# A change to a kernel

A Trainium2 kernel in raw Bass. Each change is traced through the code before it is run; then its result is given, and at the end why.

## The inputs

From the reference program:

~~~python
D_MODEL = 1024
BATCH = 1
SEQ = 512
DEPTH = 2
BLOCK = 128
EPS = 1e-6
HEAD_DIM = 64
SB_HEADS = 8
SW_HEADS = 8
SW_KV_HEADS = 2
SW_GROUP = SW_HEADS // SW_KV_HEADS
WINDOW = 128
SB_WIDTH = SB_HEADS * HEAD_DIM
SW_Q_WIDTH = SW_HEADS * HEAD_DIM
SW_KV_WIDTH = SW_KV_HEADS * HEAD_DIM
EVEN_SPLITS = [SB_WIDTH, SB_WIDTH, SB_WIDTH, SW_Q_WIDTH, SW_KV_WIDTH, SW_KV_WIDTH]
EVEN_IN_WIDTH = sum(EVEN_SPLITS)
EVEN_OUT_WIDTH = SB_WIDTH + SW_Q_WIDTH
REL_BUCKETS = 32
REL_MAX_DIST = 128
MLA_HEADS = 16
MLA_NOPE_DIM = 64
MLA_ROPE_DIM = 32
MLA_V_DIM = 64
MLA_Q_RANK = 384
MLA_KV_RANK = 256
MLA_DOWN_WIDTH = MLA_Q_RANK + MLA_KV_RANK + MLA_ROPE_DIM
ROPE_THETA = 10000.0
FFN_HIDDEN = -(-8 * D_MODEL // (3 * 256)) * 256
N_EVEN = (DEPTH + 1) // 2
N_ODD = DEPTH // 2
F32 = jnp.float32
DEPTH_2 = 1
MIX_DIM = D_MODEL
RWKV_HEADS = 8
RWKV_HEAD_DIM = 64
RWKV_DIM = RWKV_HEADS * RWKV_HEAD_DIM
LORA_W = 64
LORA_A = 64
LORA_G = 128
DIFF_HEADS = 4
DIFF_HEAD_DIM = 64
Q_BLOCK = 128
def setup_inputs(seed=0):
    out = dict(first_inputs(seed))
    for name, value in second_inputs(seed + 1).items():
        if name != "x":
            out[name + "_2"] = value
    return out
def setup_inputs(seed=0):
    import zlib
    import numpy as np
    out = dict(_drawn_inputs(seed))
    spreads = {}
    factors = {'even_sinks': 2.958,
     'mla_q_norm': 8.0,
     'mla_kv_norm': 7.014,
     'k_k_2': 8.0,
     'ln_x_b_2': 5.959,
     'lambda_q1_2': 4.301,
     'lambda_k1_2': 4.157,
     'lambda_q2_2': 5.789,
     'conv_b_2': 3.486}
    for name, (base, spread) in spreads.items():
        noise = np.random.default_rng([zlib.crc32(name.encode()), seed]).standard_normal(out[name].shape)
        drawn = base * np.exp(spread * noise) if base else spread * noise
        out[name] = __import__('jax').numpy.asarray(drawn.astype(out[name].dtype))
    for name, factor in factors.items():
        out[name] = (out[name] * factor).astype(out[name].dtype)
    return out
~~~

## The kernel

This version passes the check below. Parts that the changes do not touch are left out, as marked.

~~~python
from contextlib import ExitStack
import math
import numpy as np
import concourse.bass as bass
from concourse import mybir
F32 = mybir.dt.float32
F32R = mybir.dt.float32r
BF16 = mybir.dt.bfloat16
I32 = mybir.dt.int32
ACT = mybir.ActivationFunctionType
ALU = mybir.AluOpType
AX = mybir.AxisListType
P = 128
SEQ = 512
# ... lines 15 to 137 left out
def build(nc, d, out, scratch, stages):
# ... lines 139 to 142 left out
    for n, (name, tiles) in enumerate(NORMS):
# ... lines 144 to 155 left out
    with ExitStack() as ctx:
        def sb(name, shape, dt=F32):
            return ctx.enter_context(nc.sbuf_tensor(name, shape, dt))
        def sem(name):
            return ctx.enter_context(nc.semaphore(name))
        bank = [ctx.enter_context(nc.psum_tensor(f"bank{i}", [P, 512], F32)) for i in range(8)]
        nconst = d["const_cols"].shape[1]
        con = sb("con", [P, nconst])
        X = sb("X", [P, KT, SEQ])
# ... lines 165 to 210 left out
        turned = sem("turned")
# ... lines 212 to 234 left out
        norm_lo = sem("norm_lo")
        xh_free = sem("xh_free")
        first_normed = sem("first_normed")
        normed_out = sem("normed_out")
        scaled_out = sem("scaled_out")
        out_mean = sem("out_mean")
        out_added = sem("out_added")
        lin_ready = sem("lin_ready")
        lin_act = sem("lin_act")
        lin_free = sem("lin_free")
        g_ready = sem("g_ready")
        u_ready = sem("u_ready")
        g_out = sem("g_out")
        u_out = sem("u_out")
        silu_done = sem("silu_done")
        hid_done = sem("hid_done")
        hs_hi = sem("hs_hi")
        hs_lo = sem("hs_lo")
        down_ready = sem("down_ready")
        down_added = sem("down_added")
        cv_act = sem("cv_act")
        cv_one = sem("cv_one")
        cv_done = sem("cv_done")
        wn_s = sem("wn_s")
        wn_m = sem("wn_m")
        wn_p = sem("wn_p")
        wn_t = sem("wn_t")
        wn_pt = sem("wn_pt")
# ... lines 263 to 268 stand in the diff
        at_w = sem("at_w")
        at_t = sem("at_t")
        at_pt = sem("at_pt")
        at_o = sem("at_o")
        at_on = sem("at_on")
        ot_ready = sem("ot_ready")
        ot_turned = sem("ot_turned")
        ot_hi = sem("ot_hi")
        ot_lo = sem("ot_lo")
        sb_z = sem("sb_z")
        sb_ln = sem("sb_ln")
        sb_sp = sem("sb_sp")
        keys_zeroed = sem("keys_zeroed")
        sb_sum = sem("sb_sum")
        sb_w = sem("sb_w")
        sb_o = sem("sb_o")
        sb_ohi = sem("sb_ohi")
        sb_olo = sem("sb_olo")
        pos_loaded = sem("pos_loaded")
        rope_arg = sem("rope_arg")
        rope_ready = sem("rope_ready")
        rope_done = sem("rope_done")
        alibi_loaded = sem("alibi_loaded")
        lam_prod = sem("lam_prod")
        lam_exp = sem("lam_exp")
        sub_sum = sem("sub_sum")
        sub_rstd = sem("sub_rstd")
        krope_ready = sem("krope_ready")
# ... lines 297 to 367 left out
        qTb = region(4 * SEQ, 4, SEQ)
        kTb = region(2 * SEQ, 2, SEQ)
        vb = region(ST * P, ST, P)
        otok_e = region(ST * 512, ST, 512)
        winbias = region(8 * 256, 8, 256)
# ... lines 373 to 375 left out
        SBL = [region(1280) for _ in range(3)] + [otok_e.rearrange("p a b -> p (a b)")[:, 0:1280]]
        Pw = arena[:, base0:base0 + 4 * 516].rearrange("p (a k s) -> p a k s", a=4, k=2)
        Sw = arena[:, sb_at:sb_at + 2 * 516].rearrange("p (a k s) -> p a k s", a=2, k=2)
        PTw = arena[:, sb_at + 3072:sb_at + 3072 + 4 * 512].rearrange("p (a b) -> p a b", b=512)
# ... lines 380 to 452 left out
        S = region(512, 2, 4, CH)
# ... lines 454 to 583 left out
                        n_used += 1
                        read.append((w_used, n_used))
                    else:
                        read.append((down_ready, down_base[ffn_name] + KT))
                else:
                    n = tiles[stage][i] if stage in tiles else per_unit.get(stage, 2)
                    n_lin += n
                    if n:
                        read.append((lin_ready, n_lin))
                    else:
                        n_used += 1
                        read.append((w_used, n_used))
            return read
        read_of = units_read()
        used_base = {ffn_name: read_of[first[ffn_name + "_down"]][1] - 1 for ffn_name in hid_base}
        def tok_units(stage):
            return [u for u in range(NU) if units[u][0] == stage]
        def latent_pair(pp):
            if pp == 3:
                return pair_hi, pair_lo
            slot = 5 + pp if pp < 3 else pp - 4
            return XH[:, slot, :], XL[:, slot, :]
        LATENT_OUT = (4, 5, 6, 7, 3, 0, 1, 2)
        SCORE = (0, 1, 2, 7)
        def banded_keys(n):
            pair, i = divmod(n, 4)
            tiles = min(i + 1, 2)
# ... lines 611 to 621 stand in the diff
            return 64 * (h % 2)
        def side(h):
            return slice(CH * h, CH * (h + 1))
        def quarter(q):
            return slice(BL * q, BL * (q + 1))
        def pairs(x):
            return x.rearrange("p (a b) -> p a b", a=4)
        def compact(b, at=0):
            return pairs(bank[b][:, at:at + 4 * CH])
        def feature_blocks(x):
            return x.rearrange("p (a b) -> p a b", b=P)
        def token_major(half, t):
            return X[:, 4 * half:4 * half + 4, P * t:P * (t + 1)]
        def XT(c):
            return XTbd[c // 4][:, 4 * (c % 4):4 * (c % 4) + 4, :]
        inv = nc.dram_tensor("inverse_blocks", (3, P, BL * BL), F32, kind="Internal").ap()
        VAR, GATE = (4, 5), (6, 7)
        CENTRE = (4, 5, 7, 4)
        ABANK = (7, 5, 7, 6)
# ... lines 641 to 647 stand in the diff
        SBPIECE = (((1, 512, 512), (2, 1024, 256)), ((0, 0, 512),))
        SBOUT = (7, 3)
        KVB = (3, 7)
        block = ctx.enter_context(nc.Block())
        @block.sync
        def _(sp):
            sp.dma_start(con[:, 0:2 * P], d["const_cols"][:, 0:2 * P]).then_inc(setup_loaded, 16)
            sp.dma_start(vrow[:, :, :], d["vec_rows"].rearrange("(a p) n -> p a n", p=P)).then_inc(setup_loaded, 16)
            def load(slot, src):
                kt, n = src.shape[1], src.shape[2]
                dst = w_raw[:, slot, 0:kt * n].rearrange("p (t n) -> p t n", n=n)
                sp.dma_start(dst, src).then_inc(w_loaded[slot], 16)
            def load_plain(u):
                if u >= 2:
                    sp.wait_ge(w_lo_ready, u - 1)
                load(u % 2, units[u][1])
            def by_block(i):
                return inv[i].rearrange("(n q) (r j) -> q r n j", q=4, j=BL)
            def inverse_blocks():
                sp.wait_ge(rw_ak, 4)
                for q in range(4):
                    sp.dma_start(by_block(0)[q], Ak[quarter(q), :, quarter(q % 2)]).then_inc(inv_out, 16)
                sp.wait_ge(inv_out, 64)
                sp.dma_start(Asub.rearrange("p a b -> p (a b)"), inv[0]).then_inc(inv_in, 16)
                sp.wait_ge(inv_solved, 1)
                sp.dma_start(inv[1], XTs.rearrange("p a b -> p (a b)")).then_inc(inv_in, 16)
                sp.wait_ge(inv_solved, 2)
# ... lines 675 to 733 left out
        def _(pool):
            links = [0]
            def link(ins):
                links[0] += 1
                ins.then_inc(pool_link, 1)
                pool.wait_ge(pool_link, links[0])
            def sum_squares(name):
                for k in range(tiles_of[name] - (name == "post")):
# ... lines 742 to 748 left out
                    else:
                        pool.wait_ge(sq_used, summed(j))
                        pool.tensor_tensor(sq_acc, sq_acc, squares[:, j % 3, :], ALU.add).then_inc(sq_used, 1)
# ... lines 752 to 754 left out
            pool.wait_ge(turned, 9)
# ... lines 756 to 767 left out
            for n in range(16):
                lo = 256 - P * banded_keys(n)[2]
# ... lines 770 to 773 left out
            for s in stages:
# ... lines 775 to 781 left out
                if s == "ffn2":
# ... lines 783 to 787 left out
                    for t in range(ST):
                        for n in range(2 if t < ST - 1 else 1):
                            o = feature_blocks(fin[:, t, 512 * n:512 * (n + 1)])
                            pool.wait_ge(scaled_out, KT + 2 * t + n + 1)
                            pool.tensor_tensor(o, o, token_major(n, t), ALU.add).then_inc(out_added, 1)
                if s == "mla":
# ... lines 794 to 797 left out
                    for half in range(2):
                        for h in range(8):
# ... lines 800 to 802 left out
                            pool.tensor_tensor(qc[64:96, h, :], qc[64:96, h, :], rtmp[64:96, h % 2, :],
                                               ALU.add).then_inc(rope_done, 1)
                if s == "mix2":
# ... lines 806 to 829 left out
                    for s in range(BL - 1):
# ... lines 831 to 836 left out
                        last = pool.tensor_tensor(to, to, fresh, ALU.subtract)
                        if s < BL - 2:
                            link(last)
                    last.then_inc(inv_solved, 1)
# ... lines 841 to 861 left out
                    def inner_rows(first, last):
                        for h in range(2):
                            m = pool.tensor_copy(Aq[quarter(2 * h), 4 * first:4 * last, :],
                                                 Ak[quarter(2 * h), 4 * first:4 * last, quarter(1)])
# ... lines 866 to 879 left out
        def _(act):
            links = [0]
            def link(ins):
                links[0] += 1
                ins.then_inc(act_link, 1)
                act.wait_ge(act_link, links[0])
            def exp_and_log():
                act.preload_act_table_set("natural_log_exp_and_others")
            def split(u):
# ... lines 889 to 893 left out
                for to, frm in split_pieces(u, w_raw, w_hi):
                    last = act.activation(to, frm, ACT.Copy)
                last.then_inc(w_hi_ready, 1)
# ... lines 897 to 921 left out
            def turned_kept(k):
                act.wait_ge(turned, 10 + k + 1)
# ... lines 924 to 933 left out
            def attention(name, between=lambda n: None):
                A = ATT[name]
                groups, g0, h0 = A["list"], A["g0"], A["h0"]
                def evacuate(n):
                    g = g0 + n
                    h, gi, tiles = groups[n]
                    lo, hi = tiles[0][3], tiles[-1][3] + P * tiles[-1][2]
                    act.wait_ge(at_t, g + 1)
                    if g >= 2:
                        act.wait_ge(at_o, g - 1)
                    act.activation(PTb[:, g % 2, lo:hi], bank[3 + g % 2][:, lo:hi], ACT.Copy).then_inc(at_pt, 1)
                for n, (h, gi, tiles) in enumerate(groups):
# ... lines 946 to 952 left out
                    for i, k0, nk, c in tiles:
                        last = act.activation(Pb[:, g % 3, c:c + P * nk], src[:, c:c + P * nk], ACT.Exp,
# ... lines 955 to 957 left out
                    last.then_inc(at_p, 1)
                    between(n)
                    if n >= 1:
                        evacuate(n - 1)
                evacuate(len(groups) - 1)
            def latent_attention(half):
                A = ATT[f"mla{half}"]
                groups, g0 = A["list"], A["g0"]
                def evacuate(n):
                    g = g0 + n
                    h, gi, tiles = groups[n]
                    lo, hi = tiles[0][3], tiles[-1][3] + P * tiles[-1][2]
                    act.wait_ge(at_t, g + 1)
                    if g >= 4:
                        act.wait_ge(at_o, 2 * (g // 2) - 2)
                    act.activation(PTm[:, g % 4, lo:hi], bank[3 + g % 2][:, lo:hi], ACT.Copy).then_inc(at_pt, 1)
# ... lines 974 to 977 left out
                for n, (h, gi, tiles) in enumerate(groups):
# ... lines 979 to 983 left out
                    for i, k0, nk, c in tiles:
                        last = act.activation(Pm[:, g % 4, c:c + P * nk], src[:, c:c + P * nk], ACT.Exp,
                                              bias=negm[:, h % 2, i:i + 1], scale=qs[:, i:i + 1],
                                              accum_out=rsum[:, h % 2, i:i + 1])
                    last.then_inc(at_p, 1)
                    if n >= 2:
                        evacuate(n - 2)
                    if n % 6 == 4 and n >= 10:
                        pair_high(n // 6 - 1)
                evacuate(len(groups) - 2)
                evacuate(len(groups) - 1)
                pair_high(3)
            def banded_attention():
                def evacuate(n):
                    tiles = banded_keys(n)[2]
                    act.wait_ge(wn_t, n + 1)
                    if n >= 4:
                        act.wait_ge(wn_o, n - 3)
                    act.activation(PTw[:, n % 4, 0:2 * P * tiles], bank[n % 2][:, 0:2 * P * tiles],
                                   ACT.Copy).then_inc(wn_pt, 1)
                for n in range(16):
                    lo = 256 - P * banded_keys(n)[2]
                    act.wait_ge(wn_m, n + 1)
                    if n >= 4:
                        act.wait_ge(wn_t, n - 3)
                    for k in range(2):
                        last = act.activation(Pw[:, n % 4, k, lo:257], Sw[:, n % 2, k, lo:257], ACT.Exp, scale=-1.0,
                                              bias=wneg[:, n % 4, k:k + 1], accum_out=wsum[:, n % 4, k:k + 1])
                    last.then_inc(wn_p, 1)
                    if n == 1:
# ... lines 1014 to 1022 stand in the diff
            def even_out_high(m):
                t, at = EVEN_OUT[m]
                act.wait_ge(wn_o, 8 if m < 2 else 16)
                act.activation(XH[:, 4 + t, :], bank[at][:, :], ACT.Copy).then_inc(ot_hi, 1)
            def ln_part(h, piece):
                act.wait_ge(sb_z, 2 * h + piece + 1)
                if h >= 4 and piece == 0:
                    act.wait_ge(sb_o, h // 2 * 2 - 2)
                part = SBL[h % 4][:, 512:1280] if piece == 0 else SBL[h % 4][:, 0:512]
                for b, lo, n in SBPIECE[piece]:
                    last = act.activation(SBL[h % 4][:, lo:lo + n], bank[SBSET[h % 2][b]][:, 0:n], ACT.Abs)
                link(last)
                link(act.activation(part, part, ACT.Exp, scale=-1.0))
                act.activation(part, part, ACT.Ln, bias=1.0).then_inc(sb_ln, 1)
            def stick_breaking():
                def weights(h, piece):
                    act.wait_ge(sb_sum, 2 * h + piece + 1)
                    for b, lo, n in SBPIECE[piece]:
                        last = act.activation(SBL[h % 4][:, lo:lo + n], bank[SBSET[h % 2][b]][:, 0:n], ACT.Exp)
                    last.then_inc(sb_w, 1)
                for h in range(8):
                    weights(h, 0)
                    weights(h, 1)
                    if 2 <= h + 1 < 8:
                        ln_part(h + 1, 1)
                    if h + 2 < 8:
                        ln_part(h + 2, 0)
# ... lines 1050 to 1363 left out
        def _(dve):
            links = [0]
            def link(ins):
                links[0] += 1
                ins.then_inc(dve_link, 1)
                dve.wait_ge(dve_link, links[0])
            def split(u):
# ... lines 1371 to 1373 left out
                for (to, frm), (hi, _) in zip(split_pieces(u, w_raw, w_lo), split_pieces(u, w_raw, w_hi)):
                    last = dve.tensor_tensor(to, frm, hi.bitcast(F32), ALU.subtract)
                last.then_inc(w_lo_ready, 1)
# ... lines 1377 to 1384 left out
            def attention(name, between=lambda n: None):
# ... lines 1386 to 1388 left out
                def maxima(n):
# ... lines 1390 to 1397 left out
                    for i, k0, nk, c in tiles:
                        last = dve.tensor_reduce(rowmax[:, hh % 2, i:i + 1], src[:, c:c + P * nk], AX.X, ALU.max)
                    link(last)
# ... lines 1401 to 1416 left out
                    dve.tensor_tensor(dst, o, r, ALU.mult).then_inc(at_on, 1)
                def difference(h):
                    full = otok_d[:, :, 128 * (h // 2):128 * (h // 2) + 128]
                    dve.wait_ge(at_on, h0 + h + 1)
                    link(dve.tensor_tensor(full, full, odt, ALU.subtract))
                def squared(h):
                    full = otok_d[:, :, 128 * (h // 2):128 * (h // 2) + 128]
                    link(dve.tensor_tensor(odt, full, full, ALU.mult))
                def square_sum(h):
                    last = dve.tensor_reduce(ssd[:, 4 * (h // 2):4 * (h // 2) + 4], odt, AX.X, ALU.add)
                    if h == 7:
                        last.then_inc(sub_sum, 1)
                    else:
                        link(last)
                for n, (h, gi, tiles) in enumerate(groups):
                    maxima(n)
                    if name == "diff" and h >= 3 and h % 2:
                        (difference, squared, square_sum)[gi](h - 2)
                    if gi == 2 and h >= 1:
                        head_end(h - 1)
                    between(n)
                head_end(7)
                if name == "diff":
                    difference(7)
                    squared(7)
                    square_sum(7)
            def banded_attention():
# ... lines 1444 to 1471 stand in the diff
                t, at = EVEN_OUT[m]
                dve.wait_ge(ot_hi, ot_base["even"] + m + 1)
                dve.tensor_tensor(XL[:, 4 + t, :], bank[at][:, :], XH[:, 4 + t, :].bitcast(F32),
                                  ALU.subtract).then_inc(ot_lo, 1)
            def softplus(h, piece):
                dve.wait_ge(sb_ln, 2 * h + piece + 1)
                for b, lo, n in SBPIECE[piece]:
                    last = dve.scalar_tensor_tensor(SBL[h % 4][:, lo:lo + n], bank[SBSET[h % 2][b]][:, 0:n], 0.0,
                                                    SBL[h % 4][:, lo:lo + n], ALU.max, ALU.add)
                link(last)
            def two_parts(h, piece):
                if h >= 2:
                    dve.wait_ge(sb_sum, 2 * h - 3 + piece)
                lo, n = ((512, 768), (0, 512))[piece]
                at, to = sp_high[h % 2] + lo, sp_low[h % 2][1 - piece]
                link(dve.tensor_copy(under_arena[:, at:at + n], SBL[h % 4][:, lo:lo + n]))
                dve.tensor_tensor(under_arena[:, to:to + n], SBL[h % 4][:, lo:lo + n],
                                  under_arena[:, at:at + n].bitcast(F32), ALU.subtract).then_inc(sb_sp, 1)
            def out_pair_low(t):
                dve.wait_ge(sb_ohi, t + 1)
                dve.tensor_tensor(XL[:, t, :], bank[SBOUT[t % 2]][:, :], XH[:, t, :].bitcast(F32),
                                  ALU.subtract).then_inc(sb_olo, 1)
            def stick_breaking():
                for h in range(2, 8):
                    for piece in range(2):
                        softplus(h, piece)
                        two_parts(h, piece)
                    if h in (5, 7):
                        out_pair_low(h // 2 - 2)
                out_pair_low(2)
            def even():
                for f in range(KT):
                    dve.wait_ge(turned, f + 2)
# ... lines 1505 to 1515 left out
                for u in tok_units("even_qkv"):
# ... lines 1517 to 1522 left out
                    if j >= 4:
                        for w in (2 * j - 8, 2 * j - 7):
                            dve.wait_ge(bias_turned, w + 2)
                            dve.tensor_scalar(winbias[:, 2 * w:2 * w + 2, :],
# ... lines 1527 to 1533 left out
                            dve.scalar_tensor_tensor(qTa[:, 2 * j + t, :], b[:, :], 0.125, rstd, ALU.mult, ALU.mult)\
                                .then_inc(lin_free, 1)
                        elif j < 4:
                            if j == 2 and t == 0:
                                dve.wait_ge(keys_zeroed, 2)
                            h = 4 * (j - 2) + 2 * t
                            dve.tensor_tensor(key_tiles[h][0:64, :], b[0:64, :], rstd[0:64, :], ALU.mult)
                            dve.tensor_tensor(key_tiles[h + 1][64:128, :], b[64:128, :], rstd[64:128, :], ALU.mult)\
                                .then_inc(lin_free, 1)
                        else:
                            dve.tensor_scalar(va[:, t, 256 * (j - 4):256 * (j - 3)], b[:, 0:256], rcol[:, t:t + 1], None,
                                              ALU.mult).then_inc(lin_free, 1)
                        L += 1
                    if j == 0:
                        dve.wait_ge(consts_loaded, 16)
                        dve.tensor_copy(identB[:, :], ident)
                        dve.tensor_copy(neg[:, 0, :], C("neg_suffix"))
                        dve.tensor_copy(neg[:, 1, :], C("neg_ones"))
                        dve.tensor_copy(masks[:, 0, :], C("mask_qk"))
                        dve.tensor_copy(masks[:, 1, :], C("mask_kq")).then_inc(setup_ready, 1)
                        dve.wait_ge(side_loaded, 32)
                        dve.memset(tabx[32:33, :], 1.0).then_inc(bias_row, 1)
                        at = vcol["final_norm"]
                        dve.tensor_scalar(gain1c, vec[:, at:at + KT], 1.0 / 32, None, ALU.mult)
                        at2 = vcol["ln_attn_pre_2"]
                        dve.tensor_tensor(gain12, vec[:, at:at + KT], vec[:, at2:at2 + KT], ALU.mult).then_inc(gains_ready, 1)
                        dve.tensor_scalar(subg, V("diff_subln_2", 0), 1.0 - LAM_INIT, None, ALU.mult)
                        dve.tensor_scalar(mu1, vec[:, vcol["mu_shift_2"]:vcol["mu_shift_2"] + 14], -1.0, 1.0, ALU.mult, ALU.add)
# ... lines 1562 to 1569 stand in the diff
                split(qb[0] + 1)
                softplus(0, 0)
                softplus(0, 1)
                split(qb[1] + 1)
                two_parts(0, 0)
                two_parts(0, 1)
                for t in range(4):
                    dve.wait_ge(lin_ready, L + 1)
                    dve.tensor_tensor(qTb[:, t, :], bank[L % 4][:, :], rstd, ALU.mult).then_inc(lin_free, 1)
                    L += 1
                split(qb[1] + 2)
                dve.wait_ge(lin_ready, L + 1)
                b = bank[KVB[0]]
                dve.tensor_tensor(kTb[0:64, 0, :], b[0:64, :], rstd[0:64, :], ALU.mult)
                dve.tensor_tensor(kTb[64:128, 1, :], b[64:128, :], rstd[64:128, :], ALU.mult).then_inc(lin_free, 1)
                L += 1
                softplus(1, 0)
                softplus(1, 1)
                flat = vb.rearrange("p t n -> p (t n)")
                dve.wait_ge(lin_ready, L + 1)
                dve.tensor_tensor(flat, bank[KVB[1]][:, :], rstd, ALU.mult).then_inc(lin_free, 1)
                L += 1
                two_parts(1, 0)
                two_parts(1, 1)
                dve.wait_ge(turned, 10)
                dve.tensor_copy(flat, bank[KVB[0]][:, :]).then_inc(turned_out, 1)
                stick_breaking()
                banded_attention()
# ... lines 1598 to 1603 left out
            def residual(stage, L, name):
                for u in tok_units(stage):
                    split(u + 1)
                    for t in range(2):
# ... lines 1608 to 1614 left out
                        dve.tensor_tensor(X[:, n, :], X[:, n, :], bank[(L + n) % 4][:, :], ALU.add).then_inc(lin_free, 1)
# ... lines 1616 to 1625 left out
            def ffn(s):
# ... lines 1627 to 1713 left out
                for p in range(KT):
                    n = DOWN_ORDER[s][p]
                    dve.wait_ge(down_ready, down_base[s] + p + 1)
                    dve.tensor_tensor(X[:, n, :], X[:, n, :], bank[p][:, :], ALU.add).then_inc(down_added, 1)
# ... lines 1718 to 1720 left out
            def add_normed():
                dve.wait_ge(rstd_ready, norm_use["post"] + 1)
                dve.wait_ge(first_normed, KT)
                for k in range(KT):
# ... lines 1725 to 1727 left out
                    dve.tensor_tensor(X[:, k, :], X[:, k, :], Y2[:, k, :], ALU.add).then_inc(normed_out, 1)
# ... lines 1729 to 1733 left out
            def sum_square(k):
# ... lines 1735 to 1738 left out
                if k == 1:
                    dve.wait_ge(ss_ready, norm_use["fpre"])
                    dve.tensor_tensor(sq_acc, squares[:, (j - 1) % 3, :], squares[:, j % 3, :], ALU.add).then_inc(sq_used, 2)
                else:
                    dve.wait_ge(sq_used, summed(j))
                    dve.tensor_tensor(sq_acc, sq_acc, squares[:, j % 3, :], ALU.add).then_inc(sq_used, 1)
            def last_norm():
                dve.wait_ge(side_loaded, 64)
                for t in range(ST):
                    dve.wait_ge(sq_ready, n_sq + 2 * t + 2)
                    dve.scalar_tensor_tensor(fmean[:, t:t + 1], fsq[:, 2 * t:2 * t + 1], EPS, fsq[:, 2 * t + 1:2 * t + 2],
                                             ALU.add, ALU.add).then_inc(out_mean, 1)
# ... lines 1751 to 1757 left out
                dve.tensor_tensor(o, o, token_major(1, ST - 1), ALU.add).then_inc(normed_out, 1)
            def taps(i, c, half, t):
                dve.wait_ge(cv_act, i * 4 + (t + 1))
                dve.scalar_tensor_tensor(cv[:, t, 1:SEQ], raw_u[:, t, 0:SEQ - 1], V3(i, c, 1, half), cv[:, t, 1:SEQ],
                                         ALU.mult, ALU.add).then_inc(cv_one, 1)
                dve.wait_ge(cv_one, i * 4 + (t + 1))
                dve.scalar_tensor_tensor(cv[:, t, 2:SEQ], raw_u[:, t, 0:SEQ - 2], V3(i, c, 0, half), cv[:, t, 2:SEQ],
                                         ALU.mult, ALU.add).then_inc(cv_done, 1)
            def lambda_sums():
# ... lines 1767 to 1771 left out
                dve.tensor_reduce(lam[:, 0:2], t, AX.X, ALU.add).then_inc(lam_prod, 1)
            def rope_table():
# ... lines 1774 to 1779 left out
                link(dve.tensor_scalar(t0, tab, 1.0 / (2 * math.pi), turn, ALU.mult, ALU.add))
                link(dve.tensor_scalar(t0, t0, 12582912.0, 12582912.0, ALU.add, ALU.subtract))
# ... lines 1782 to 1784 left out
                link(dve.scalar_tensor_tensor(tab, t0, -c1, tab, ALU.mult, ALU.add))
                link(dve.scalar_tensor_tensor(tab, t0, -c2, tab, ALU.mult, ALU.add))
                link(dve.scalar_tensor_tensor(tab, t0, -c3, tab, ALU.mult, ALU.add))
                link(dve.tensor_scalar(tab, tab, phase, 3.1415925, ALU.add, ALU.min))
                dve.tensor_scalar(tab, tab, -3.1415925, sign, ALU.max, ALU.mult).then_inc(rope_arg, 1)
            def latent_attention(half):
                A = ATT[f"mla{half}"]
                groups, g0 = A["list"], A["g0"]
                def maxima(n):
# ... lines 1794 to 1797 left out
                    for i, k0, nk, c in tiles:
                        last = dve.tensor_reduce(rowmax[:, h % 2, i:i + 1], bank[SCORE[g % 4]][:, c:c + P * nk], AX.X, ALU.max)
                    link(last)
                    dve.tensor_tensor(negm[:, h % 2, i0:i1 + 1], rowmax[:, h % 2, i0:i1 + 1], nqs[:, i0:i1 + 1],
                                      ALU.mult).then_inc(at_m, 1)
                def normalised(n):
# ... lines 1804 to 1808 left out
                    for i, k0, nk, c in tiles:
                        w = Pm[:, g % 4, c:c + P * nk]
                        last = dve.tensor_scalar(w, w, rsum[:, h % 2, i:i + 1], None, ALU.mult)
                    last.then_inc(at_w, 1)
# ... lines 1813 to 1825 left out
            def mla():
                L = lin_base["mla"]
                for u in tok_units("mla_down"):
# ... lines 1829 to 1832 left out
                    for t in range(2):
# ... lines 1834 to 1837 left out
                        else:
# ... lines 1839 to 1851 left out
                            dve.tensor_tensor(krope[64:96, :], krope[64:96, :], rtmp[64:96, 0, :],
                                              ALU.add).then_inc(krope_ready, 1)
# ... lines 1854 to 1896 left out
            def mix2():
                L = lin_base["mix2"]
                dve.wait_ge(lam_exp, 1)
                link(dve.scalar_tensor_tensor(lam[:, 2:3], lam[:, 0:1], LAM_INIT, lam[:, 1:2], ALU.add, ALU.subtract))
                acts = 24
                for u in tok_units("rwkv_in"):
# ... lines 1903 to 1905 left out
                    if i == 0:
                        second_squares()
                        dve.wait_ge(sq_used, all_summed("pre"))
                        dve.scalar_tensor_tensor(sq_acc2, sq_acc, EPS, sq_acc2, ALU.mult, ALU.add).then_inc(sq_mixed, 1)
# ... lines 1910 to 1966 left out
                dve.tensor_tensor(facl[:, :, 0:NCH - 1], cend[:, :, 0:NCH - 1], cmid[:, :, 1:NCH], ALU.add)\
                   .then_inc(rw_facl, 1)
                for j in range(4):
                    value(j)
                    dve.wait_ge(rw_vm, j + 1)
                    dve.scalar_tensor_tensor(vv[:, j, :], bank[CENTRE[j]][:, :], -1.0 / 64, vv[:, j, :],
                                             ALU.mult, ALU.add).then_inc(rw_vc, 1)
# ... lines 1974 to 1995 left out
            def second_squares():
                for k in range(KT):
# ... lines 1998 to 2002 left out
                    else:
                        dve.tensor_tensor(sq_acc2, sq_acc2, squares[:, j % 3, :], ALU.add).then_inc(sq_used, 1)
            def shifted(j, acts):
                dve.wait_ge(lin_act, acts)
                to = rwkv_tile(j)
                dve.scalar_tensor_tensor(to[:, 1:SEQ], shift[:, j % 3, 0:SEQ - 1], V("mu_shift_2", j),
                                         to[:, 1:SEQ], ALU.mult, ALU.add).then_inc(shift_in, 1)
            def decays(t):
# ... lines 2011 to 2014 left out
                link(dve.tensor_tensor_scan(RT[:, 4, :], resets, sgw[:, t, :], 0.0, ALU.mult, ALU.add))
# ... lines 2016 to 2033 left out
            def rwkv_chunks():
                def keys(c):
# ... lines 2036 to 2057 left out
                keys(0)
# ... lines 2059 to 2065 left out
                for c in range(NCH):
                    if c + 1 < NCH:
                        keys(c + 1)
# ... lines 2069 to 2077 left out
                        else:
                            link(dve.tensor_tensor(new, S[:, c % 2, :, :], compact(2), ALU.add))
# ... lines 2080 to 2084 left out
                    dve.tensor_tensor(y, y, compact(3), ALU.add).then_inc(rw_yc, 1)
                    if c + 1 < NCH:
                        inverse(c + 1)
            def group_norm():
                def finish(t):
# ... lines 2090 to 2095 left out
                    dve.scalar_tensor_tensor(Xi[:, t % 2, :], y, V("ln_x_b_2", t), bank[GATE[t % 2]][:, :],
                                             ALU.add, ALU.mult).then_inc(gn_out, 1)
# ... lines 2098 to 2114 left out
            dve.wait_ge(turned, 1)
# ... lines 2116 to 2120 left out
        def _(pe):
# ... lines 2122 to 2268 left out
                    m.then_inc(at_t, 1)
                def values(n):
                    h, gi, tiles = groups[n]
                    g = g0 + n
                    pp = 4 * half + h // 2
                    pe.wait_ge(at_pt, g + 2)
                    if gi == 0 and pp >= 2:
                        pe.wait_ge(ot_lo, ot_base["mla"] + pp - 1)
                    for i, k0, nk, c in tiles:
                        for j in range(nk):
                            for e in range(2):
                                m = pe.matmul(bank[5 + pp % 2][64 * e:64 * e + 64, P * i:P * (i + 1)],
                                              vm[:, k0 + j, 64 * (h + e):64 * (h + e) + 64],
                                              PTm[:, (g + e) % 4, c + P * j:c + P * (j + 1)],
                                              start=(j == 0), stop=(j == nk - 1))
                    m.then_inc(at_o, 2)
                N = len(groups)
                scores(0)
                pe.wait_ge(lin_free, L)
                scores(1)
                scores(2)
                for n in range(N):
                    if n + 3 < N:
                        scores(n + 3)
                    turn(n)
                    if n >= 3 and n % 2 == 1:
                        values(n - 3)
                values(N - 2)
# ... lines 2297 to 2311 stand in the diff
                            m = pe.transpose(bank[n % 2][:, P * (k * tiles + j):P * (k * tiles + j + 1)],
                                             Pw[:, n % 4, k, c:c + P], ident)
# ... lines 2314 to 2320 stand in the diff
                        pe.wait_ge(ot_lo, ot_base["even"] + 2)
                    for j in range(tiles):
                        for k in range(2):
                            h, c = banded_head(pair, k), P * (k * tiles + j)
                            m = pe.matmul(bank[(7, 3)[k]][side(h % 2), P * i:P * (i + 1)],
                                          vb[:, i + 1 - tiles + j, 64 * k:64 * k + 64], PTw[:, n % 4, c:c + P],
# ... lines 2327 to 2336 stand in the diff
                    if n > 10:
                        values(n - 3)
                for n in range(13, 16):
                    values(n)
            def z(h):
                for piece, keys in enumerate(((1, 3, 2), (0,))):
                    if h >= 2:
                        pe.wait_ge(sb_w, 2 * h - 3 + piece)
                    for j in keys:
                        bk, c = SBANK[j]
                        o = bank[SBSET[h % 2][bk]]
                        pe.matmul(o[:, c:c + SEQ - P * j], key_tiles[h][:, P * j:P * (j + 1)], qTa[:, h // 2, P * j:SEQ],
                                  start=(j != 3), stop=True, skip_group_check=True)
                        m = pe.matmul(o[:, c:c + P], identB[:, :], masks[:, 1, :], start=False, stop=True,
                                      skip_group_check=True)
                    m.then_inc(sb_z, 1)
            def suffix(h):
                for piece, keys in enumerate(((3, 2, 1), (0,))):
                    pe.wait_ge(sb_sp, 2 * h + piece + 1)
                    for j in keys:
                        bk, c = SBANK[j]
                        o = bank[SBSET[h % 2][bk]]
                        for e in range(3, j - 1, -1):
                            n, at = SEQ - P * e, SBOFF[e]
                            to = o[:, c + P * (e - j):c + SEQ - P * j]
                            low = sp_low[h % 2][0] if e == 0 else sp_low[h % 2][1] - 512 + at
                            for part in (sp_high[h % 2] + at, low):
                                m = pe.matmul(to, neg[:, 0 if e == j else 1, :], under_arena[:, part:part + n],
                                              start=False, stop=True, skip_group_check=True)
                    m.then_inc(sb_sum, 1)
            def values_turned(L):
                pe.wait_ge(lin_free, L)
                for t in range(ST):
                    m = pe.transpose(bank[KVB[0]][:, P * t:P * (t + 1)], vb[:, t, :], ident)
                m.then_inc(turned, 1)
            def stick_breaking(L):
                def values(t):
                    pe.wait_ge(sb_w, 4 * t + 4)
                    if t == 1:
                        pe.wait_ge(turned_out, 10)
                    if t >= 2:
                        pe.wait_ge(sb_olo, t - 1)
                    for j in range(4):
                        for e in range(2):
                            h = 2 * t + e
                            m = pe.matmul(bank[SBOUT[t % 2]][side(e), P * j:SEQ], va[:, j, 64 * h:64 * h + 64],
                                          SBL[h % 4][:, SBOFF[j]:SBOFF[j] + SEQ - P * j], start=(j == 0), stop=(j == 3))
                    m.then_inc(sb_o, 2)
                z(2)
                values_turned(L)
# ... lines 2387 to 2393 stand in the diff
                        values(h // 2 - 1)
                    if h + 2 < 8:
                        z(h + 2)
                values(3)
            def even():
                L = lin_base["even"]
                def turn(f):
                    pe.wait_ge(x_loaded[f], 16)
                    if f >= 4:
                        pe.wait_ge(turned_out, f - 2)
                    for i in range(ST):
                        m = pe.transpose(bank[4 + f % 4][:, P * i:P * (i + 1)], xtok[:, i, P * f:P * (f + 1)], ident)
                    m.then_inc(turned, 1)
                for i in range(6):
                    pe.matmul(bank[2][:, 0:2 * P], ident, con[:, 0:2 * P], start=True, stop=True)
                for f in range(3):
                    turn(f)
                for u in tok_units("even_qkv"):
                    j = u - first["even_qkv"]
                    if j >= 1:
                        unit(u)
                    if j == 0:
                        hi, lo = wv(u, 256, KT)
                        for k in range(KT):
                            if k + 3 < KT:
                                turn(k + 3)
                            if k == 4:
# ... lines 2421 to 2478 left out
            def ffn(s):
# ... lines 2480 to 2493 left out
                def turn_kept(k):
# ... lines 2495 to 2503 left out
                    m.then_inc(turned, 1)
# ... lines 2505 to 2524 left out
                def pair(i, part):
# ... lines 2526 to 2545 left out
                else:
                    first_pair()
                    pair(0, 1)
                with pe.Fori(1, HT // 2) as i:
                    pair(i, 0)
                    pair(i, 1)
# ... lines 2552 to 2751 left out
            def inner(t):
# ... lines 2753 to 2755 left out
                for c in range(NCH):
                    for r in (side(0), side(1)):
# ... lines 2758 to 2760 left out
            def rwkv_chunks():
                def part(t, n=CH):
                    return slice(n * t, n * (t + 1))
                sides = [side(0), side(1)]
                def keys(c):
# ... lines 2766 to 2823 left out
                keys(0)
# ... lines 2825 to 2828 left out
                for c in range(NCH):
# ... lines 2830 to 2845 left out
                    if c + 1 < NCH:
                        keys(c + 1)
# ... lines 2848 to 2930 left out
            m.then_inc(turned, 1)
# ... lines 2932 to 2957 left out
~~~

## The check

Each version is built for the chip and then run in the instruction-level simulator with its race detector on. The run must end, and the outputs must be finite and agree with the reference within bounds. A version can fail by a data race, a semaphore race, a deadlock, NaN or inf, wrong values, a read of memory that it has not written, or a refusal by the build. The simulator fills memory that was never written with NaN and refuses most reads of bytes that still belong to an earlier tile.

## Change 1, to the kernel above

~~~diff
--- before.py
+++ after.py
@@ -263,6 +263,7 @@
         wn_o = sem("wn_o")
         wn_r = sem("wn_r")
         wn_w = sem("wn_w")
+        wn_pd = sem("wn_pd")
         at_s = sem("at_s")
         at_m = sem("at_m")
         at_p = sem("at_p")
@@ -611,11 +612,14 @@
             return pair, i, tiles, slice(P * (i + 1 - tiles), P * (i + 1))
         def banded_head(pair, k):
             return pair if k == 0 else 4 + (pair ^ 1)
+        def turned_by_vector(n):
+            return n % 3 == 2
+        def banded_bank(n, k):
+            c = 256 * (n % 2)
+            return bank[WSCORE[n // 2 % 2][k]][:, c:c + P * banded_keys(n)[2]]
         def two_heads(x, pair):
             first_head, other = banded_head(pair, 0), banded_head(pair, 1)
             return x[:, first_head:other + 1:other - first_head]
-        def by_key_head(x, tiles):
-            return x[:, 0:2 * P * tiles].rearrange("p (k s) -> p k s", k=2)
         def chunk(n):
             return slice(n * CH, (n + 1) * CH)
         def base_of(h):
@@ -641,7 +645,7 @@
         PRE = (4, 5, 7, 4, 5, 7, 4, 5)
         TURN_BANK = (0, 1, 0, 1, 6, 7, 0, 1)
         EVEN_OUT = ((0, 7), (2, 3), (1, 7), (3, 3))
-        WSCORE = (4, 5, 6, 2)
+        WSCORE = ((4, 5), (6, 2))
         SBOFF = {0: 0, 1: 512, 3: 896, 2: 1024}
         SBANK = {0: (0, 0), 1: (1, 0), 3: (1, 384), 2: (2, 0)}
         SBSET = ((4, 5, 6), (0, 1, 2))
@@ -1014,9 +1018,8 @@
                         out_pair(3)
                     if n in (10, 11):
                         even_out_high(n - 10)
-                    if n >= 2:
+                    if n >= 2 and not turned_by_vector(n - 2):
                         evacuate(n - 2)
-                evacuate(14)
                 evacuate(15)
                 even_out_high(2)
                 even_out_high(3)
@@ -1444,28 +1447,39 @@
                 def maxima(n):
                     pair, i, tiles, _ = banded_keys(n)
                     lo = 256 - P * tiles
-                    dve.wait_ge(wn_s, n + 1)
+                    dve.wait_ge(wn_s, n // 2 * 2 + 2)
                     if n >= 2:
                         dve.wait_ge(wn_p, n - 1)
                     if i < 2:
                         dve.tensor_copy(Sw[:, n % 2, :, 256:257], two_heads(nsinks, pair).unsqueeze(2))
-                    link(dve.scalar_tensor_tensor(Sw[:, n % 2, :, lo:256], by_key_head(bank[WSCORE[n % 4]], tiles), -0.125,
-                                                  two_heads(winbias, pair)[:, :, lo:256], ALU.mult, ALU.add))
+                    for k in range(2):
+                        last = dve.scalar_tensor_tensor(Sw[:, n % 2, k, lo:256], banded_bank(n, k), -0.125,
+                                                        winbias[:, banded_head(pair, k), lo:256], ALU.mult, ALU.add)
+                    link(last)
                     dve.tensor_reduce(wneg[:, n % 4, :], Sw[:, n % 2, :, lo:257], AX.X, ALU.min).then_inc(wn_m, 1)
                 def reciprocal(n):
                     dve.wait_ge(wn_p, n + 1)
                     if n >= 4:
                         dve.wait_ge(wn_w, n - 3)
                     dve.reciprocal(wrinv[:, n % 4, :], wsum[:, n % 4, :]).then_inc(wn_r, 1)
+                def evacuate(n):
+                    tiles = banded_keys(n)[2]
+                    dve.wait_ge(wn_t, n + 1)
+                    if n >= 4:
+                        dve.wait_ge(wn_o, n - 3)
+                    dve.tensor_copy(PTw[:, n % 4, 0:2 * P * tiles], bank[n % 2][:, 0:2 * P * tiles]).then_inc(wn_pd, 1)
                 for n in range(16):
                     maxima(n)
-                    if n == 1:
-                        out_pair_low(3)
                     if n >= 1:
                         reciprocal(n - 1)
+                    if n == 2:
+                        out_pair_low(3)
+                    if n >= 2 and turned_by_vector(n - 2):
+                        evacuate(n - 2)
                     if n in (11, 12):
                         even_out_low(n - 11)
                 reciprocal(15)
+                evacuate(14)
                 even_out_low(2)
                 even_out_low(3)
             def even_out_low(m):
@@ -1562,8 +1576,6 @@
                         dve.tensor_scalar(ka1, vec[:, vcol["k_a_2"]:vcol["k_a_2"] + 4], -1.0, 1.0, ALU.mult, ALU.add)
                     if j == 1:
                         dve.tensor_scalar(nsinks, sinks, -1.0, None, ALU.mult)
-                        dve.memset(kTb[64:128, 0, :], 0.0)
-                        dve.memset(kTb[0:64, 1, :], 0.0)
                         dve.wait_ge(bias_turned, 1)
                         dve.tensor_copy(brow[0:8, 0:384], bank[4][0:8, 0:384]).then_inc(bias_row_ready, 1)
                 qb = tok_units("even_qb")
@@ -2297,15 +2309,22 @@
             def banded_scores(n):
                 pair, i, tiles, keys = banded_keys(n)
                 if n >= 4:
-                    pe.wait_ge(wn_m, n - 3)
-                pe.matmul(by_key_head(bank[WSCORE[n % 4]], tiles), qTb[:, pair, P * i:P * (i + 1)], kTb[:, :, keys],
-                          start=True, stop=True).then_inc(wn_s, 1)
+                    pe.wait_ge(wn_m, n // 2 * 2 - 2)
+                for k in range(2):
+                    m = pe.matmul(banded_bank(n, k), qTb[side(k), pair, P * i:P * (i + 1)], kTb[side(k), k, keys],
+                                  start=True, stop=True)
+                m.then_inc(wn_s, 1)
             def banded_attention():
+                def turned(n):
+                    if turned_by_vector(n):
+                        pe.wait_ge(wn_pd, (n + 1) // 3)
+                    else:
+                        pe.wait_ge(wn_pt, n + 1 - (n + 1) // 3)
                 def turn(n):
                     tiles = banded_keys(n)[2]
                     pe.wait_ge(wn_w, n + 1)
                     if n >= 2:
-                        pe.wait_ge(wn_pt, n - 1)
+                        turned(n - 2)
                     for k in range(2):
                         for j in range(tiles):
                             c = 256 - P * tiles + P * j
@@ -2314,7 +2333,7 @@
                     m.then_inc(wn_t, 1)
                 def values(n):
                     pair, i, tiles, _ = banded_keys(n)
-                    pe.wait_ge(wn_pt, n + 1)
+                    turned(n)
                     if n == 0:
                         pe.wait_ge(sb_olo, 4)
                     if n == 8:
@@ -2327,10 +2346,12 @@
                                           start=(j == 0), stop=(j == tiles - 1))
                     m.then_inc(wn_o, 1)
                 pe.wait_ge(sb_w, 16)
+                banded_scores(2)
                 banded_scores(3)
                 for n in range(16):
-                    if n + 4 < 16:
+                    if n % 2 == 0 and n + 4 < 16:
                         banded_scores(n + 4)
+                        banded_scores(n + 5)
                     turn(n)
                     if 2 <= n < 10:
                         values(n - 2)
@@ -2387,7 +2408,7 @@
                 for h in range(1, 8):
                     if h == 7:
                         pe.wait_ge(sb_w, 14)
-                        for n in range(3):
+                        for n in range(2):
                             banded_scores(n)
                     suffix(h)
                     if h % 2 == 0:
~~~

### Trace

1. The diff, in order.
   - New semaphore `wn_pd`.
   - New `turned_by_vector(n)` and `banded_bank(n, k)`; `by_key_head` removed.
   - `WSCORE` becomes two bank pairs, (4, 5) and (6, 2).
   - ACT skips `evacuate(n - 2)` for vector-turned n and loses `evacuate(14)`.
   - DVE: `maxima` waits for a pair of scores and runs one subtract per k; new `evacuate` into `PTw` from banks 0/1; `out_pair_low(3)` moves to n == 2; `evacuate(14)` is added at the end.
   - The two zeroing memsets of `kTb` go.
   - PE: two 64-row matmuls per score, new waits, a local function `turned`, scores issued in pairs, and `range(3)` becomes `range(2)` at h == 7.

2. Without the memsets, `kTb[64:128, 0]` and `kTb[0:64, 1]` are never written. Does anything printed read them? The scores now read `kTb[side(k), k, keys]`, and `side(h)` is `slice(CH * h, CH * (h + 1))`. `values` puts a 64-column product on `side(h % 2)`, so CH is 64. DVE writes `kTb[0:64, 0, :]` and `kTb[64:128, 1, :]`, exactly the halves read. The old product added zeros over the other 64 rows, so the value is the same. `qTb[side(k), pair, ...]` starts at the same partition as `kTb`, at 0 or 64, a legal row tile.

3. Two row tiles now run close together. The Trainium skill's PSUM page says different row tiles may not write one bank at once. For n = 0, k = 0 writes bank 4 and k = 1 bank 5; for n = 1 the same banks at column 256, with the same row tile per bank. For n = 2 and 3 they are banks 6 and 2. No bank receives both row tiles. Widths: n = 0 has one tile (columns 0:128), n = 1 two (256:512), so each half fits its 512 columns.

4. The second score of a pair uses `start=True` in the bank that holds the first. Is the first lost? The same page says such a matmul clears the bits of the bank and not its data, and each score is one complete matmul that nothing later accumulates on. The data of n = 0 survives for DVE.

5. Could PE write a bank while DVE reads it? `maxima(n)` waits `wn_s >= n // 2 * 2 + 2`: 2 for n = 0 and 1, 4 for 2 and 3, 16 for 14 and 15. Both writers of the pair are then finished. In return, scores(4) and (5) wait `wn_m >= 2`, (6) and (7) wait 4, (14) and (15) wait 12. The `wn_m` increment is on the reduce, which follows `link(last)`, after both bank reads. For 14 and 15 the banks are 6 and 2, whose readers were maxima(10) and (11): count 12 is right.

6. First use of those banks after stick breaking: at h == 7, `sb_w >= 14` means both pieces of weights(6) are done, which frees banks 4, 5, 6. Scores 0 and 1 need 4 and 5. Scores 2 and 3 come after `pe.wait_ge(sb_w, 16)`, so bank 2, used by h = 7, is free too. Scores 0 and 1 come after `values_turned`, which waits on `lin_free`, as scores 0 to 2 did.

7. Evacuation counts. Vector trips are n = 2, 5, 8, 11, 14; ACT does 0, 1, 3, 4, 6, 7, 9, 10, 12, 13, 15. `turned(2)` wants `wn_pd >= 1`, `turned(14)` 5. `turned(0)` wants `wn_pt >= 1`, `turned(3)` 4 - 1 = 3 (0, 1, 3), `turned(15)` 16 - 5 = 11. All match. In the ACT loop n = 15 evacuates 13, then 15 follows; DVE takes 2 at n = 4, 5 at 7, 8 at 10, 11 at 13, and 14 after the loop. Nothing is skipped or doubled.

8. Bank and slot reuse across two evacuating engines. turn(4) overwrites bank 0 after `turned(2)`, the DVE copy. turn(5) waits `turned(3)`, the ACT copy. `PTw` slot n % 4 is rewritten only after `wn_o >= n - 3`, meaning values(n - 4) has read it: evacuate(5) wants 2, evacuate(14) wants 11. values(n) waits `turned(n)`. No two engines touch one bank or slot unordered. The DVE copy is PSUM to SBUF, which VectorE can do.

9. Does the moved DVE work form a cycle? First trips: maxima(0), maxima(1), reciprocal(0), maxima(2) (`wn_s` 4, from scores issued before the PE loop), reciprocal(1), then `out_pair_low(3)`, which needs ACT's `out_pair(3)`, printed just before n 10/11's branch; its guard line is left out. The old DVE placement at n == 1 fits an ACT issue early in the loop. PE meets `sb_olo` 4 only in values(0) at its n = 2. Scores(2) and (3) do not wait on it.
   At n = 4 DVE does maxima(4) (`wn_s` 6, issued at PE n = 0), reciprocal(3), evacuate(2), needing turn(2). turn(2) needs `wn_w` 3, fed by reciprocal(2) at DVE n = 3, and follows scores(6) and (7), needing `wn_m` 4. Both are already met.

10. Middle and last trips. DVE n = 10: evacuate(8) needs turn(8), which follows scores(12) and (13) with `wn_m >= 10`, met by maxima(9). DVE n = 11: even_out_low(0) needs ACT's even_out_high(0) with `wn_o` 8; values(7) at PE n = 9 needs reciprocal(9), already done. values(8) at PE n = 11 needs `ot_lo` + 2, from DVE n = 12, which needs `wn_s` 14 (scores 13, PE n = 8). DVE n = 14 needs `wn_s` 16, given at PE n = 10. After the loop, evacuate(14) needs turn(14) and values(10), both reachable before values(14); even_out_low(2), which needs `wn_o` 16, comes after it. The chain ends.

11. Names: local `turned` hides the semaphore only inside PE's `banded_attention`, whose printed body never increments or waits on that semaphore. `values_turned` is outside. No printed line still uses `by_key_head`. The new subtract uses `winbias[:, banded_head(pair, k), lo:256]`, the same heads that `two_heads` selected, with P * tiles columns on every operand.

12. `Sw` and `PTw` lie over stick-breaking memory. maxima(0) now waits for a later score than before, and DVE's `PTw` write waits on a PE turn issued after values(3), with PE matmuls completing in program order. Later users of bank 2 on PE follow turn(15), which needs `wn_w` 16 and so maxima(15).

13. Forecast: no fault found. The riskiest new access is DVE's copy of bank n % 2 into `PTw` beside ACT's copies; the split counts in `turned(n)` and `wn_o >= n - 3` close it. What remains unseen is the total of semaphores and the pool lines. A pass is expected.

Verdict before the run: it passes the check (chance of passing: 88 in 100).

### Result

The version passed the check. It also gave the right result on a Trainium2 chip.

## Why change 1 passed

A near version failed with a data race:

~~~text
PsumBankConflict: PSUM bank conflict (core 0): DVE READ(bank6) and the earlier PE WRITE(bank6) both use PSUM bank 6, partitions 0-31, and nothing orders them: the earlier instruction is PE instruction #846 and engine DVE is only synchronized with PE instructions through #845.
Prior Instruction I-6593 :  PE Matmult out=[dt.float32@bank6_set+256:[[512, 128], [1, 256]]] in=[dt.float32@arena_set+13568:[[25856, 64], [1, 256]], dt.float32@arena_set+11648:[[25856, 64], [1, 128]]] start_tensor_calc=True stop_tensor_calc=True tile_size=(64, 128) tile_position=(0, 0) 
[cut]
~~~

From that version to this one:

~~~diff
--- before.py
+++ after.py
@@ -1448,5 +1448,5 @@
                     pair, i, tiles, _ = banded_keys(n)
                     lo = 256 - P * tiles
-                    dve.wait_ge(wn_s, n + 1)
+                    dve.wait_ge(wn_s, n // 2 * 2 + 2)
                     if n >= 2:
                         dve.wait_ge(wn_p, n - 1)
~~~

The change puts two blocks of scores into each PSUM bank: `c = 256 * (n % 2)` with `WSCORE[n // 2 % 2][k]`, so blocks 2 and 3 share banks 6 and 2. DVE reading block n must therefore not start while PE can still write block n + 1 in that bank. The line that secures this is `dve.wait_ge(wn_s, n // 2 * 2 + 2)`: for n = 2 it waits for 4, so both blocks' matmuls have finished.

The near version kept `dve.wait_ge(wn_s, n + 1)`. For an even n that waits for the first block only. Its message shows this: PE wrote `bank6_set+256`, 256 columns wide, with 64-row operands at `tile_position=(0, 0)`, which is the k = 0 half of an odd block. DVE's read of bank 6 was synchronized only through PE #845, one instruction short of #846. The columns were disjoint; the bank and partitions were not. Which blocks met is not printed; likely 2 and 3.

The rule is in the message and on the Trainium skill's PSUM page: two engines on one bank and quadrant must be ordered, whatever columns they use.

In the other direction `pe.wait_ge(wn_m, n // 2 * 2 - 2)` holds PE until both earlier blocks have been read.

The trace in hindsight. The forecast was right. Step 5 decided it: the pair count in `maxima`, recounted as 2, 4 and 16, and the return counts 2, 4 and 12.

Step 11's "P * tiles columns on every operand" stands, since the subtract stops at column 256. Step 12's "Later users of bank 2 on PE follow turn(15), which needs `wn_w` 16" is unchecked rather than false: those users are in left-out lines.

Step 9 is false in "its guard line is left out": the guard is `if n == 1:`, the last line printed in ACT's `banded_attention` before the hunk that opens with `out_pair(3)`. Step 6 rested on `values_turned` waiting for the projections. The pass settles for the simulator the doubts about the semaphore total and the pool lines. The chip's right result is a separate run.

To carry over. When a change packs two blocks into one PSUM bank and quadrant, check that the reader of the first waits for the second block's write, or that write for the reader, and that the next write is ordered with both reads, even where the columns are disjoint.
